# A change to a kernel

A Trainium2 kernel in Tile. Each change is traced through the code before it is run; then its result is given, and at the end why.

## The inputs

From the reference program:

~~~python
D_MODEL = 1024
BATCH = 1
SEQ = 1024
DEPTH = 1
D_MIX = D_MODEL
ML_HEADS = 4
ML_DH = 96
ML_W = ML_HEADS * ML_DH
ML_CHUNK = 64
ML_CONV = 4
SB_HEADS = 6
SB_DH = 64
SB_W = SB_HEADS * SB_DH
SB_BLOCK = 128
S5_GROUP_CH = 16
S5_W = D_MIX - ML_W - SB_W
S5_GROUPS = S5_W // S5_GROUP_CH
S5_STATE = 64
S5_DT_MIN = 1e-3
S5_DT_MAX = 1e-1
D_FF = 2816
FFN_CONV = 3
EPS = 1e-6
IN_WIDTHS = (2 * ML_W, ML_W, ML_W, 2 * ML_HEADS, SB_W, SB_W, SB_W, S5_W)
N_IN = 4 * ML_W + 2 * ML_HEADS + 3 * SB_W + S5_W
kernel_name = 'hymba_style_mlstm_stickbreak_s5_hybrid'
_first_inputs = setup_inputs
_narrow_inputs = setup_inputs
~~~

The reference program's inputs, by name, type and shape:

~~~text
x: float32 [1, 1024, 1024]
norm_mix_g: float32 [1, 1024]
w_in: float32 [1, 1024, 2952]
ml_conv_w: float32 [1, 4, 768]
ml_conv_b: float32 [1, 768]
ml_gate_b: float32 [1, 8]
ml_out_g: float32 [1, 4, 96]
sb_q_g: float32 [1, 64]
sb_k_g: float32 [1, 64]
sb_out_g: float32 [1, 6, 64]
s5_a_re: float32 [1, 16, 64]
s5_a_im: float32 [1, 16, 64]
s5_log_dt: float32 [1, 16]
s5_b_re: float32 [1, 16, 64, 16]
s5_b_im: float32 [1, 16, 64, 16]
s5_c_re: float32 [1, 16, 16, 64]
s5_c_im: float32 [1, 16, 16, 64]
s5_d: float32 [1, 16, 16]
s5_glu_w: float32 [1, 256, 256]
s5_glu_b: float32 [1, 256]
s5_out_g: float32 [1, 256]
w_out: float32 [1, 1024, 1024]
norm_ffn_g: float32 [1, 1024]
ffn_w_up: float32 [1, 1024, 5632]
ffn_conv_w: float32 [1, 3, 2816]
ffn_w_down: float32 [1, 2816, 1024]
~~~

## The kernel

This version passes the check below. Parts that the changes do not touch are left out, as marked.

~~~python
from contextlib import ExitStack
import numpy as np
import concourse.bacc as bacc
import concourse.bass as bass
import concourse.tile as tile
from concourse import mybir
from concourse.bass_utils import run_bass_kernel_spmd
F32 = mybir.dt.float32
F32R = mybir.dt.float32r
BF16 = mybir.dt.bfloat16
I32 = mybir.dt.int32
AF = mybir.ActivationFunctionType
ALU = mybir.AluOpType
AX = mybir.AxisListType
PSUM = bass.MemoryType.PSUM
DRAM = bass.MemoryType.DRAM
P = 128
T = 1024
NT = T // P
D = 1024
KD = D // P
EPS = 1e-6
NEG = -1e30
MLH, MLD = 4, 96
SBH, SBD = 6, 64
S5G, S5H, S5P = 16, 16, 64
CH = 8
NCH = T // CH
FF = 2816
# ... lines 30 to 36 stand in the diff
AHEAD, BEHIND = 3, 2
PREP_AT = 2
MIX_ORDER = (3, 4, 5, 6, 7, 0, 1, 2)
RELU_ACT = (1, 3, 5, 7)
COPY_ACT = range(9)
O_QK, O_V, O_O, O_IF, O_SQ, O_SK, O_SV, O_U = 0, 768, 1152, 1536, 1544, 1928, 2312, 2696
PRM = {}
_n = 0
for _name, _w in (
    ("gmix", KD), ("gffn", KD), ("mlg", 3), ("sbg", 3), ("s5g", 2), ("glub", 2),
    ("convw", 24), ("convb", 6), ("gateb", 8), ("qg", 1), ("kg", 1), ("fconv", NF * 3),
):
    PRM[_name] = (_n, _n + _w)
    _n += _w
NPRM = _n
P5 = {}
_n = 0
for _name, _w in (
    ("are", 8), ("aim", 8), ("ldt", 8), ("bre", 128), ("bim", 128), ("cre", 128), ("cim", 128),
    ("dd", 256),
):
    P5[_name] = (_n, _n + _w)
    _n += _w
NP5 = _n
CST = {}
_n = 0
for _name, _w in (
    ("ident", P), ("flip", P), ("sbmask", P), ("mlmask", P), ("last", P), ("triu", P), ("delta", 512),
# ... lines 65 to 67 left out
NCST = _n
def run(steps):
    for _ in steps:
        pass
class Kernel:
# ... lines 73 to 75 left out
    def pool(self, name, bufs=1, side=None, space=None, waits=None):
        st = ExitStack()
        self.open.append(st)
        kw = {} if space is None else {"space": space}
        if waits is not None:
            kw["reuse_waits"] = waits
        p = st.enter_context(self.tc.tile_pool(name=name, bufs=bufs, side=side, **kw))
        return st, p
# ... lines 84 to 87 left out
    def add(self, out, a, b, eng=None):
        self.tt(out, a, b, ALU.add, eng)
    def sub(self, out, a, b, eng=None):
        self.tt(out, a, b, ALU.subtract, eng)
    def ts(self, out, a, s1, op0, s2=None, op1=None, eng=None):
        kw = {} if op1 is None else {"op1": op1}
        (eng or self.nc.vector).tensor_scalar(out=out, in0=a, scalar1=s1, scalar2=s2, op0=op0, **kw)
    def stt(self, out, a, s, b, op0, op1):
        self.nc.vector.scalar_tensor_tensor(out=out, in0=a, scalar=s, in1=b, op0=op0, op1=op1)
    def act(self, out, a, f, bias=None, scale=None):
        kw = {}
        if bias is not None:
            kw["bias"] = bias
        if scale is not None:
            kw["scale"] = scale
        self.nc.scalar.activation(out=out, in_=a, func=f, **kw)
    def rsqrt(self, y, ss, v, t, mean, eps):
        self.ts(v, ss, mean, ALU.mult, eps, ALU.add)
        self.act(t, v, AF.Ln)
        self.act(y, t, AF.Exp, scale=-0.5)
        self.stt(t, y, -0.5, y, ALU.mult, ALU.mult)
        self.mul(t, t, v)
        self.stt(y, t, 1.5, y, ALU.add, ALU.mult)
    def wunit(self, src, n, eng=None, act=False):
        with self.tc.high_priority():
            return self.wunit_(src, n, eng, act=act)
    def wunit_(self, src, n, eng, step=512, act=False):
        nc = self.nc
        raw = self.wp.tile([P, 512], F32, tag="wr", name="wr", bufs=3)
        hi, lo = self.wtile("wh")
        for at in range(0, n, step):
# ... lines 119 to 123 left out
    def wgroup(self, src, eng=None, act=False):
        return [self.wunit(src[kp], 512, eng, act) for kp in range(4)]
    def mm3(self, ps, pairs):
        run(self.mm3_steps(ps, pairs))
    def mm3_steps(self, ps, pairs, n=0, of=None):
        last = (of or 3 * len(pairs)) - 1
        for (lh, ll), (rh, rl) in pairs:
            for l, r in ((lh, rh), (lh, rl), (ll, rh)):
                self.nc.tensor.matmul(out=ps, lhsT=l, rhs=r, start=n == 0, stop=n == last)
                n += 1
            yield 3 * max(0.107, ps.shape[-1] * 0.000422)
    def tok_major(self, group, N, src, evict, per=2):
        run(self.tok_units(group, N, src, evict, per))
    def tok_units(self, group, N, src, evict, per=2):
        for t in range(NT):
            ps = self.pj.tile([P, 512], F32, tag="pj", name="pj")
            pairs = []
            for k in range(KD):
                kp, k2 = divmod(k, per)
                tsl = slice(t * P, (t + 1) * P)
                csl = slice(k2 * N, (k2 + 1) * N)
                pairs.append(
                    ((src[k][0][:, tsl], src[k][1][:, tsl]), (group[kp][0][:, csl], group[kp][1][:, csl]))
                )
            yield from self.mm3_steps(ps[:, :N], pairs)
            evict(t, ps[:, :N])
    def feat_pairs(self, group, m, half, src, ks=range(KD)):
        pairs = []
        hs = slice(half * 512, half * 512 + 512)
        for k in ks:
            kp, k2 = divmod(k, 2)
            csl = slice(k2 * 256 + m * P, k2 * 256 + (m + 1) * P)
            pairs.append(
                ((group[kp][0][:, csl], group[kp][1][:, csl]), (src[k][0][:, hs], src[k][1][:, hs]))
            )
        return pairs
    def feat_units(self, group, src, evict, ks=range(KD)):
        for m in range(2):
            for half in range(2):
                ps = self.pj.tile([P, 512], F32, tag="pj", name="pj")
                yield from self.mm3_steps(ps, self.feat_pairs(group, m, half, src, ks))
                evict(m, half, ps)
    def spend(self, fill, cost):
        self.due += cost
        while self.due > 0:
            got = next(fill, None)
            if got is None:
                return
            self.due -= got
    def rstd_rows(self, S, col, R, tmp_pool, mean):
        nc = self.nc
        ps = self.tr.tile([P, 512], F32, tag="tr", name="tr")
        for t in range(NT):
            nc.tensor.matmul(out=ps[:, t:t + 1], lhsT=S[:, t * P:(t + 1) * P], rhs=self.ones[:, 0:1], start=True, stop=True)
        v = tmp_pool.tile([P, NT], F32, tag="rs_v", name="rs_v")
        t_ = tmp_pool.tile([P, NT], F32, tag="rs_t", name="rs_t")
        self.rsqrt(col, ps[:, :NT], v, t_, mean, EPS)
        yield
        ps = self.tr.tile([P, 512], F32, tag="tr", name="tr")
        nc.tensor.transpose(out=ps[0:NT, 0:P], in_=col, identity=self.ident)
        row = tmp_pool.tile([NT, P], F32, tag="rs_r", name="rs_r")
        nc.scalar.copy(out=row, in_=ps[0:NT, 0:P])
        rd = self.dram.tile([1, T], F32, name="rd")
        nc.sync.dma_start(out=rd.rearrange("o (t p) -> (o t) p", p=P), in_=row)
        nc.sync.dma_start(out=R, in_=rd.broadcast_to([P, T]))
    def run(self):
        nc, a = self.nc, self.a
        L, Rt = "left", "right"
        st_c, cp = self.pool("const", side=L)
        st_w, self.wp = self.pool("wst", side=L)
        st_h, hp = self.pool("hT", side=L)
        st_d, self.dram = self.pool("dram", space=DRAM)
        st_tr, self.tr = self.pool("tr", bufs=2, space=PSUM)
        st_pj, self.pj = self.pool("pj", bufs=2, space=PSUM)
        st_pz, self.pz = self.pool("pz", bufs=3, space=PSUM)
# ... lines 199 to 205 stand in the diff
        self.ident, self.flip, self.last, self.triu = C("ident"), C("flip"), C("last"), C("triu")
        self.delta = C("delta")
        self.ones = cp.tile([P, P], F32, name="ones")
        nc.vector.memset(self.ones, 1.0)
        self.identb = cp.tile([P, P], BF16, name="identb")
        self.sbmask = cp.tile([P, P], BF16, name="sbmask")
        self.mlmask = cp.tile([P, P], BF16, name="mlmask")
        self.R = cp.tile([P, T], F32, name="R")
        self.col = cp.tile([P, NT], F32, name="col")
        hT = [(hp.tile([P, T], F32R, name=f"hh{k}"), hp.tile([P, T], F32R, name=f"hl{k}")) for k in range(KD)]
        self.hT = hT
        h5 = keep.tile([P, 2, T], F32, name="h5")
        self.h5 = [h5[:, m, :] for m in range(2)]
        self.yg = h5.rearrange("p m (g c) -> p (m g) c", c=NCH)
        self.sbv_all = keep.tile([P, NT, SBH * SBD], F32, name="sbv")
        self.sbv = sbv = [self.sbv_all[:, j, :] for j in range(NT)]
        self.gz = keep.tile([P, NT, 8], F32, name="gz")
        st_e, ep = self.pool("s5", side=Rt)
        p5 = ep.tile([P, NP5], F32, name="p5")
        st_x, xp = self.pool("xst", side=L)
        S2 = ep.tile([P, 2, T], F32, tag="AB", name="S2")
        S = [S2[:, i, :] for i in range(2)]
        ugroup = []
        gm = self.prm("gmix")
        self.act(self.col, self.ones[:, 0:NT], AF.Square)
        self.qg8 = cp.tile([P, 1], F32, name="qg8")
        for k in range(KD):
            xk = xp.tile([P, T], F32, tag="xk", name="xk", bufs=KD)
            cuts = [slice(0, T)] if k else [slice(0, 512), slice(512, T)]
            for c in cuts:
                nc.sync.dma_start(out=xk[:, c], in_=a["xT"][k][:, c])
                if k == 0 and c.start == 0:
                    nc.sync.dma_start(out=prm, in_=a["prm"])
                    ugroup.append(self.wunit_(a["w_u"][0], 512, None, 256, True))
            if k and k % 2 == 0:
                ugroup.append(self.wunit_(a["w_u"][k // 2], 512, None, act=True))
            if k == 1:
                nc.sync.dma_start(out=p5, in_=a["p5"])
            if k == 5:
                nc.sync.dma_start(out=cst, in_=a["cst"])
            for c in cuts:
                self.act(hT[k][0][:, c], xk[:, c], AF.Copy, scale=gm[:, k:k + 1])
                self.stt(hT[k][1][:, c], xk[:, c], gm[:, k:k + 1], hT[k][0][:, c].bitcast(F32), ALU.mult, ALU.subtract)
            if k < 2:
                self.act(S[k], xk, AF.Square)
            else:
                sq = ep.tile([P, T], F32, tag="CD"[k % 2], name="sq")
                self.act(sq, xk, AF.Square)
                self.add(S[k % 2], S[k % 2], sq)
        self.add(S[0], S[0], S[1])
        self.ts(self.qg8, self.prm("qg"), SBD ** -0.5, ALU.mult)
        NV = SBH * SBD
        vgroup = []
        for k in range(KD):
            raw = self.wp.tile([P, 512], F32, tag="wr", name="wr", bufs=3)
            nc.sync.dma_start(out=raw[:, :NV + 8], in_=a["w_vg"][k])
            w = xp.tile([P, 2, 512], F32, tag="xk", name="wvg", bufs=KD)
            hi, lo = (w[:, i, :NV + 8].bitcast(F32R) for i in range(2))
            nc.scalar.copy(out=hi, in_=raw[:, :NV + 8])
            self.sub(lo, raw[:, :NV + 8], hi.bitcast(F32))
            vgroup.append((hi, lo))
# ... lines 267 to 271 left out
        for m in range(2):
            for half in range(2):
                pool, tag = (self.pv, "pv") if (m, half) == (1, 1) else (self.pz, "pz")
                ups[m, half] = pool.tile([P, 512], F32, tag=tag, name="ups")
        for k in range(KD):
# ... lines 277 to 287 left out
        for _ in range(6 * KD):
# ... lines 289 to 327 left out
        st_g, gp = self.pool("mlg", side=Rt)
# ... lines 329 to 331 left out
        st_g.close()
        st_b, bp = self.pool("mlb", side=Rt)
# ... lines 334 to 338 left out
        for c, _ in enumerate(self.ml_chunks(bp)):
# ... lines 340 to 353 left out
        st_b.close()
        st_m.close()
# ... lines 356 to 358 left out
    def mix_parts(self, st_h):
        nc = self.nc
        st_h.close()
        self.st_mx, mx = self.pool("mix", side="left")
        self.mix = mix = [(mx.tile([P, T], F32R, name=f"mh{k}"), mx.tile([P, T], F32R, name=f"ml{k}")) for k in range(KD)]
        def turned(k):
            src = [self.sg[:, t, :] for t in range(NT)] if k < 3 else self.sbv
            gain = self.prm("mlg" if k < 3 else "sbg")[:, k % 3:k % 3 + 1]
            hi, lo = mix[k]
            for half in range(2):
                cols = slice(half * 512, half * 512 + 512)
                ps = self.tr.tile([P, 512], F32, tag="tr", name="tr")
                for q in range(4):
                    nc.tensor.transpose(out=ps[:, q * P:(q + 1) * P], in_=src[half * 4 + q][:, (k % 3) * P:(k % 3 + 1) * P], identity=self.ident)
                self.act(hi[:, cols], ps, AF.Copy, scale=gain)
                self.stt(lo[:, cols], ps, gain, hi[:, cols].bitcast(F32), ALU.mult, ALU.subtract)
# ... lines 375 to 377 left out
        yield "S5"
        for m in range(2):
            hi, lo = (x.rearrange("p (c j) -> p j c", j=CH) for x in mix[6 + m])
            src = self.h5[m].rearrange("p (j c) -> p j c", j=CH)
            nc.scalar.copy(out=hi, in_=src)
            self.sub(lo, src, hi.bitcast(F32))
        yield "mLSTM"
        for k in range(3):
            turned(k)
    def mixed(self, st_r):
        nc, a = self.nc, self.a
        mix = self.mix
        for st in st_r:
            st.close()
        _, self.wq = self.pool("wst2", side="right", waits="tile")
        self.st_ha, hp = self.pool("ha", side="right", waits="tile")
        pair = lambda pool, n: [(pool.tile([P, HT], F32R, name=f"{n}h{k}"), pool.tile([P, HT], F32R, name=f"{n}l{k}")) for k in range(4)]
        self.B = {n: pair(hp, n) for n in ("b11", "b21")}
        self.st_x2, xp = self.pool("x2", side="right", waits="tile")
        self.x2 = x2 = [[xp.tile([P, HT], F32, name=f"x2_{k}_{half}") for half in range(2)] for k in range(KD)]
        self.xd = self.dram.tile([KD, P, T], F32, name="xd")
        st_y, yp = self.pool("x2t", side="right", waits="tile")
        halves = (slice(0, HT), slice(HT, T))
# ... lines 401 to 407 stand in the diff
            nc.sync.dma_start(out=self.xd[n][:, hs], in_=x)
# ... lines 409 to 423 stand in the diff
            for half in range(2):
                for m in range(2):
                    if n == 0:
                        pool, tag = (self.pj, "pj") if half == 0 else (self.pz, "pz")
                        first[m, half] = pool.tile([P, 512], F32, tag=tag, name="first")
                    run(self.mm3_steps(first[m, half], self.feat_pairs(g, m, half, mix, ks), n, 24))
                    if n:
                        evict(m, half, first[m, half])
        for half in range(2):
            for p in range(1, 4):
                g = [self.wpart(a["w_out"][p][kp], ("wh", "wx")[p % 2]) for kp in range(4)]
                for m in range(2):
# ... lines 436 to 447 stand in the diff
            self.B[n] = pair(hp, n)
    def norm(self, k, half):
        x = self.x2[k][half]
        self.stt(x, x, self.prm("gffn")[:, k:k + 1], self.R[:, half * HT:half * HT + HT], ALU.mult, ALU.mult)
        return x
    def split(self, parts, x):
        hi, lo = parts
        self.nc.scalar.copy(out=hi, in_=x)
        self.sub(lo, x, hi.bitcast(F32))
    def wtile(self, tag):
        pool, lt, n = (self.wp, "wl", 6) if tag == "wh" else (self.wq, "wy", 4)
        return pool.tile([P, 512], F32R, tag=tag, name=tag, bufs=n), pool.tile([P, 512], F32R, tag=lt, name=lt, bufs=n)
    def wpart(self, src, tag):
        raw = self.wp.tile([P, 512], F32, tag="wr", name="wr", bufs=3)
        self.nc.sync.dma_start(out=raw, in_=src)
        w = self.wtile(tag)
        self.split(w, raw)
        return w
    def combos(self):
        x2, B = self.x2, self.B
        for k in range(4):
            b11, b12, b21, b22 = x2[k][0], self.norm(k, 1), x2[4 + k][0], self.norm(4 + k, 1)
            self.sub(b11, b12, b11)
            t2 = self.wq.tile([P, HT], F32, tag="ss", name="t2", bufs=3)
            self.sub(t2, b22, b11)
            self.split(B["t2"][k], t2)
            self.sub(b21, b21, t2)
        yield
        for k in range(4):
            b12, b22 = x2[k][1], x2[4 + k][1]
            self.sub(b12, b22, b12)
            self.split(B["t3"][k], b12)
        for n, half, at in (("t1", 0, 0), ("t4", 0, 4), ("b22", 1, 4)):
            for k in range(4):
                self.split(B[n][k], x2[at + k][half])
    def ffn(self):
# ... lines 484 to 494 stand in the diff
            self.split(w, x)
            return w
        def load(f, at):
            pool, tag, c = ((self.wp, "wr", 3), (wq, "wv", 2), (wq, "wt", 2))[min(at, 2)]
            r = pool.tile([P, 512], F32, tag=tag, name=tag, bufs=c)
            nc.sync.dma_start(out=r, in_=a["w_up"][f][at])
            return r
        def gate_row(f, split=True):
            raw = [load(f, at) for at in range(2)]
            return raw, {n: parts(x, "wx") for n, x in ((1, raw[0]), (2, raw[1]))} if split else {}
        def others(f, raw, w):
            (a11, a12), a21, a22 = raw, load(f, 2), load(f, 3)
            s1, s2, s3 = (wq.tile([P, 512], F32, tag="ss", name="ss", bufs=3) for _ in range(3))
# ... lines 508 to 516 stand in the diff
            return w
        def product(ps, w, b, more=False):
            n = 0
            for k in range(4):
                (rh, rl), lh, ll = B[b][k], *(x[:, k * P:(k + 1) * P] for x in w)
                for l, r in ((lh, rh), (lh, rl), (ll, rh)):
                    nc.tensor.matmul(out=ps, lhsT=l, rhs=r, start=n == 0 and not more, stop=n == 11, skip_group_check=more)
                    n += 1
        st_fa, fa = self.pool("ffa", side="left", waits="tile")
        half_tile = lambda n, c: fa.tile([P, HT], F32, tag=n, name=n, bufs=c)
        kept = {f: self.dram.tile([2, P, HT], F32, name=f"kept{f}") for f in range(NPRE)}
        begun = {}
        def keep(f, i):
            if i == 1:
                begun[f] = bank("w"), gate_row(f)[1]
            pw, w = begun[f]
            product(pw, w[i], ("b11", "b21")[i - 1], i == 2)
            s = half_tile("p1", 4)
# ... lines 535 to 540 stand in the diff
            keep(f, 2)
        combos = self.combos()
        next(combos)
        ws = others(0, *gate_row(0, False))
        run(combos)
        self.st_x2.close()
        st_fb, fb = self.pool("ffb", side="right", waits="tile")
        gs = [fb.tile([P, T + 2], F32, name=f"gs{i}") for i in range(2)]
        for pad in gs:
# ... lines 550 to 557 stand in the diff
                nc.sync.dma_start(out=pad[:, 2:2 + HT], in_=kept[f][1])
            else:
# ... lines 560 to 579 stand in the diff
            self.act(c, pad[:, 0:T], AF.Copy, scale=cw[:, f, 0:1])
            for i in range(1, 3):
# ... lines 582 to 589 stand in the diff
                ws = others(after, *gate_row(after, after not in kept))
# ... lines 591 to 632 stand in the diff
        cb = self.prm("convb")
        for p in ps:
            g = self.wgroup(self.a["w_qk"][p], self.nc.gpsimd)
            raws = {}
            def evict(m2, half, ps):
                m = 2 * p + m2
                raw = qp.tile([P, HT + 3], F32, tag="raw", name="raw", bufs=2)
                if half == 0:
                    nc.vector.memset(raw[:, 0:3], 0.0)
                else:
                    nc.vector.tensor_copy(out=raw[:, 0:3], in_=raws[m2][:, HT:HT + 3])
                raws[m2] = raw
                at = half * HT
                self.mul(raw[:, 3:HT + 3], ps, self.R[:, at:at + HT])
                acc = qp.tile([P, HT], F32, tag="cacc", name="cacc", bufs=2)
                self.act(acc, raw[:, 0:HT], AF.Identity, scale=cw[:, m, 0:1], bias=cb[:, m:m + 1])
                for i in range(1, 4):
                    self.stt(acc, raw[:, i:i + HT], cw[:, m, i:i + 1], acc, ALU.mult, ALU.add)
                nc.sync.dma_start(out=self.qkd[m * P:(m + 1) * P, at:at + HT], in_=acc)
            yield from self.feat_units(g, self.hT, evict)
    def ml_load(self, mp):
        self.qk = [mp.tile([MLD, T], F32, name=f"qk{h}") for h in range(8)]
        for h in range(8):
            self.nc.sync.dma_start(out=self.qk[h], in_=self.qkd[h * MLD:(h + 1) * MLD, :])
            self.act(self.qk[h], self.qk[h], AF.Silu)
    def ml_gates(self, mp, gp):
# ... lines 659 to 664 left out
        self.act(l, l, AF.Exp, scale=-1.0)
        self.act(l, l, AF.Ln, bias=1.0)
        self.ts(lf, fg, 0.0, ALU.min)
        self.sub(lf, lf, l)
        nc.vector.tensor_copy(out=it, in_=ig)
        b = sm("gb")
        ps = self.tr.tile([P, 512], F32, tag="tr", name="tr")
# ... lines 672 to 674 left out
        for n, src in (("lfr", lf), ("itr", it)):
            rows[n] = gp.tile([MLH, T], F32, name=n)
            for half in range(2):
                ps = self.tr.tile([P, 512], F32, tag="tr", name="tr")
                for q in range(4):
                    nc.tensor.transpose(out=ps[0:MLH, q * P:(q + 1) * P], in_=src[:, half * 4 + q, :], identity=self.ident)
# ... lines 681 to 684 left out
        ps = self.tr.tile([P, 512], F32, tag="tr", name="tr")
# ... lines 686 to 689 left out
        ps = self.tr.tile([P, 512], F32, tag="tr", name="tr")
        nc.tensor.matmul(out=ps[:, 0:32], lhsT=self.last, rhs=flat(m), start=True, stop=True)
        nc.vector.tensor_copy(out=flat(ml), in_=ps[:, 0:32])
        ps = self.tr.tile([P, 512], F32, tag="tr", name="tr")
        nc.tensor.matmul(out=ps[:, 0:32], lhsT=self.last, rhs=flat(b), start=True, stop=True)
# ... lines 695 to 700 left out
        self.sub(av, it, b)
        self.stt(bmv, b, -0.5 * float(np.log(MLD)), m, ALU.add, ALU.subtract)
        for at, src in ((0, av), (64, bmv)):
            hi, lo = ab[:, :, at:at + 4], ab[:, :, at + 32:at + 36]
            nc.vector.tensor_copy(out=hi.bitcast(F32R), in_=src)
# ... lines 706 to 709 left out
        self.act(self.em, m, AF.Exp, scale=-1.0)
# ... lines 711 to 715 left out
        self.al = mp.tile([100, NT, P], F32R, name="al")
# ... lines 717 to 719 left out
        for at in (64, 96):
            nc.gpsimd.memset(ones[at:at + 4], 1.0)
        for half in range(2):
            ps = self.tr.tile([P, 512], F32, tag="tr", name="tr")
# ... lines 724 to 731 left out
    def ml_vo(self, ps):
        nc = self.nc
        def put(p):
            def f(t, ps):
                o0, vcols = 0, (256, 128, 0)[p]
                lo = 256 * p
                if vcols:
                    hh, d = divmod(lo, MLD)
                    at = 0
                    while at < vcols:
                        hh, d = divmod(lo + at, MLD)
                        n = min(MLD - d, vcols - at)
                        self.act(self.vt[t][:, hh, d:d + n], ps[:, at:at + n], AF.Copy, scale=self.col[:, t:t + 1])
                        at += n
                if vcols < 256:
                    n = 256 - vcols
                    o0 = (0, 0, 128)[p]
                    sg = self.sg[:, t, o0:o0 + n]
                    self.act(sg, ps[:, vcols:256], AF.Copy, scale=self.col[:, t:t + 1])
            return f
# ... lines 752 to 754 left out
    def ml_chunks(self, mp):
# ... lines 756 to 759 left out
        for c in range(NT):
# ... lines 761 to 768 left out
            pe = self.pz.tile([P, MLH, P], F32, tag="pz", name="pz")
# ... lines 770 to 773 left out
            pss = self.pz.tile([P, MLH, P], F32, tag="pz", name="pz")
# ... lines 775 to 777 left out
            pn = self.pv.tile([P, 512], F32, tag="pv", name="pv")
# ... lines 779 to 784 left out
                pi = self.pz.tile([P, 512], F32, tag="pz", name="pz")
# ... lines 786 to 793 left out
            dn, s2, fv, ft, fr = sm("dn"), sm("s2"), sm("mfv"), sm("mft"), sm("mfr")
# ... lines 795 to 800 left out
            sq = mp.tile([P, MLH, MLD], F32, tag="msq", name="msq", bufs=2)
# ... lines 802 to 809 left out
            pk = self.tr.tile([P, 512], F32, tag="tr", name="tr")
# ... lines 811 to 814 left out
            pc = self.tr.tile([P, 512], F32, tag="tr", name="tr")
# ... lines 816 to 827 left out
    def sb_proj(self, p):
# ... lines 829 to 833 left out
        def evict(t, ps):
            self.act(zq[t], ps, AF.Copy, scale=self.col[:, t:t + 1])
            sq = zp.tile([P, 256], F32, tag="zsq", name="zsq")
            if early:
                self.act(sq, ps, AF.Square, scale=self.col[:, t:t + 1])
            else:
                self.mul(sq, zq[t], zq[t], nc.gpsimd)
            nc.vector.tensor_reduce(out=ss[:, t, :], in_=sq.rearrange("p (h d) -> p h d", h=4), axis=AX.X, op=ALU.add)
# ... lines 842 to 844 left out
        t_ = zp.tile([P, NT, 4], F32, tag="ft", name="ft")
# ... lines 846 to 855 left out
    def sb_prep(self, h):
# ... lines 857 to 860 left out
        ring, tag = (self.tr, "tr") if h else (self.pz, "pz")
        for half, c in ((1, 0), (0, 1), (0, 0), (1, 1)):
            hs = slice(half * 512, half * 512 + 512)
            at = c * 256 + h % 2 * P
            ps = ring.tile([P, 512], F32, tag=tag, name=tag)
            for q in range(4):
                t = half * 4 + q
                src = self.zn[7 - t if c else t][:, at:at + P]
# ... lines 869 to 913 left out
        for at, (i, b) in enumerate(blocks):
# ... lines 915 to 918 left out
        z = self.pz.tile([P, 512], F32, tag="pz", name="pz")
        for i, b, at, m in segs:
# ... lines 921 to 931 left out
        self.act(l, l, AF.Exp, scale=-1.0)
# ... lines 933 to 937 left out
        for i, b, at, m in segs:
# ... lines 939 to 949 left out
        ps = self.tr.tile([P, 512], F32, tag="tr", name="tr")
# ... lines 951 to 953 left out
        (nc.scalar.copy if n in COPY_ACT else nc.vector.tensor_copy)(out=aT, in_=ps)
# ... lines 955 to 959 left out
            self.sb_out = self.pv.tile([P, NT, SBD], F32, tag="pv", name="pv")
        out = self.sb_out
        for i, b, at, m in segs:
# ... lines 963 to 968 left out
    def sb_norm(self, sp):
        nc = self.nc
        ss = sp.tile([P, NT, SBH], F32, name="hss")
        for t in range(NT):
            sq = sp.tile([P, SBH * SBD], F32, tag="hsq", name="hsq", bufs=2)
            self.mul(sq, self.sbv[t], self.sbv[t], nc.gpsimd)
            nc.vector.tensor_reduce(out=ss[:, t, :], in_=sq.rearrange("p (h d) -> p h d", h=SBH), axis=AX.X, op=ALU.add)
        fac, v_, t_ = (sp.tile([P, NT, SBH], F32, name=n) for n in ("hfac", "hfv", "hft"))
# ... lines 977 to 1008 left out
    def cmul(self, outr, outi, ar, ai, br, bi, t1, t2, eng=None):
# ... lines 1010 to 1020 left out
    def powers(self, ep, x, top):
        n = 1
        while n < top:
            m = min(n, top - n)
            shp = list(x.shape[:-1]) + [m]
            t1, t2 = (ep.tile([P, 2, 8, 32], F32, tag=tag, name="pw")[:, :, :, 0:min(m, 32)] for tag in ("va", "vb"))
# ... lines 1027 to 1031 left out
    def s5_prep(self, ep, p5):
        nc, a = self.nc, self.a
        NP = 8
        gp = nc.gpsimd
        Q = lambda n: p5[:, P5[n][0]:P5[n][1]]
# ... lines 1037 to 1041 left out
        dt, _ = self.exp_acc(ep, Q("ldt"), NP, "ed", False)
# ... lines 1043 to 1045 left out
        th = sm("th")
# ... lines 1047 to 1056 left out
        sn, s2, cm1, cs = sm("sn"), sm("s2"), sm("cm1"), sm("cs")
        self.act(sn, th, AF.Sin)
        self.act(s2, th, AF.Sin, scale=0.5)
# ... lines 1060 to 1063 left out
        t1, t2 = ep.tile([P, 2, NP], F32, name="q1"), ep.tile([P, 2, NP], F32, name="q2")
# ... lines 1065 to 1086 left out
        u1, u2 = ep.tile([P, 2, NP, 16], F32, tag="va", name="u1"), ep.tile([P, 2, NP, 16], F32, tag="vb", name="u2")
# ... lines 1088 to 1107 left out
        for i in range(3):
            to = (w, w, W2[:, :, :, 1])[i]
# ... lines 1110 to 1127 left out
    def s5_mats(self, ep, Wr, Wi, r8, Zr, Zi, H, br, bi, dd):
        nc = self.nc
        NP = 8
# ... lines 1131 to 1133 left out
        for src, dst in ((Zr, Mr), (Zi, Mi)):
            for q4 in range(2):
                ps = self.tr.tile([P, 512], F32, tag="tr", name="tr")
# ... lines 1137 to 1145 left out
            ps = self.tr.tile([P, 512], F32, tag="tr", name="tr")
# ... lines 1147 to 1158 left out
    def s5_main(self, ep, Wr, Wi, r8, Mr, Mi, H, Kg):
        nc, a = self.nc, self.a
        NP = 8
# ... lines 1162 to 1164 left out
        for j in range(CH):
            src = self.ud.rearrange("m (g h) (j c) -> j h (m g) c", g=8, j=CH)[j]
# ... lines 1167 to 1171 left out
                ps[c] = self.tr.tile([P, 512], F32, tag="tr", name="tr")
# ... lines 1173 to 1219 left out
                ps = self.tr.tile([P, 512], F32, tag="tr", name="tr")
# ... lines 1221 to 1232 left out
    def s5_tail(self, tp, yd):
        nc = self.nc
        gw = self.wp.tile([P, 2, 256], F32, tag="wr", name="wr", bufs=3)
# ... lines 1236 to 1240 left out
        for half in range(2):
            hs = slice(half * 512, half * 512 + 512)
            for m in range(2):
                ps = self.tr.tile([P, 512], F32, tag="tr", name="tr")
                for k in range(2):
                    nc.tensor.matmul(out=ps, lhsT=gw[:, k, m * P:(m + 1) * P], rhs=y[k][:, hs], start=k == 0, stop=k == 1)
                self.act(sg[:, m, hs], ps, AF.Identity, bias=self.prm("glub")[:, m:m + 1])
        yield
        self.act(sg, sg, AF.Sigmoid)
        for m in range(2):
            self.mul(y[m], sg[:, m], y[m])
            self.act(sg[:, m], y[m], AF.Square)
        yield
        for half in range(2):
            hs = slice(half * 512, half * 512 + 512)
            ps = self.tr.tile([P, 512], F32, tag="tr", name="tr")
            for m in range(2):
                nc.tensor.matmul(out=ps, lhsT=self.ones, rhs=sg[:, m, hs], start=m == 0, stop=m == 1)
            v, t_ = sg[:, 0, hs], sg[:, 1, hs]
            self.rsqrt(self.R[:, hs], ps, v, t_, 1.0 / 256, EPS)
            yield
        for m in range(2):
            self.stt(y[m], y[m], self.prm("s5g")[:, m:m + 1], self.R, ALU.mult, ALU.mult)
TABLE_SET = {AF.Exp: 6, AF.Ln: 6, AF.Sin: 9, AF.Gelu_apprx_tanh: 11, AF.Sigmoid: 2, AF.Silu: 18}
def place_tables(nc):
    n, have = 0, None
    for block in nc.main_func.blocks:
        todo = block.instructions
        at = 0
        while at < len(todo):
            ins = todo[at]
            need = TABLE_SET.get(ins.func) if isinstance(ins, mybir.InstActivation) else None
            if need is not None and need != have:
# ... lines 1274 to 1278 left out
def _pack(w, cols):
    w = w[:, cols]
    n = w.shape[1]
    return np.ascontiguousarray(w.reshape(4, 2, P, n).transpose(0, 2, 1, 3).reshape(4, P, 2 * n))
def _r(lo, n):
    return list(range(lo, lo + n))
def _constants():
    c = np.zeros((P, NCST), np.float32)
    i = np.arange(P)
    put = lambda n, v: c.__setitem__((slice(0, v.shape[0]), slice(CST[n][0], CST[n][0] + v.shape[1])), v)
    put("ident", np.eye(P, dtype=np.float32))
    put("flip", np.eye(P, dtype=np.float32)[::-1])
    put("sbmask", np.where(i[:, None] + i[None, :] <= P - 1, np.float32(NEG), np.float32(0)))
    put("mlmask", np.where(i[:, None] > i[None, :], np.float32(NEG), np.float32(0)))
    last = np.zeros((P, P), np.float32)
    last[P - 1] = 1
    put("last", last)
    put("triu", (i[:, None] <= i[None, :]).astype(np.float32))
    dl = np.zeros((100, 4, P), np.float32)
    for h in range(4):
        dl[h::32, h] = 1
    put("delta", dl.reshape(100, 512))
    return c
def host(inputs):
    x = {k: np.asarray(v) for k, v in inputs.items()}
    f = np.float32
    o = {}
    o["xT"] = np.ascontiguousarray(x["x"][0].T).reshape(KD, P, T)
    w = x["w_in"][0]
    o["w_u"] = _pack(w, _r(O_U, 256))
    o["w_vg"] = np.ascontiguousarray(w[:, _r(O_SV, SBH * SBD) + _r(O_IF, 8)].reshape(KD, P, SBH * SBD + 8))
    o["w_sqk"] = np.stack([_pack(w, _r(O_SQ + 128 * p, 128) + _r(O_SK + 128 * p, 128)) for p in range(3)])
    o["w_qk"] = np.stack([_pack(w, _r(O_QK + 256 * p, 256)) for p in range(3)])
    o["w_vo"] = np.stack([_pack(w, _r(O_V + 256 * p, 256)) for p in range(3)])
# ... lines 1313 to 1322 stand in the diff
        prm[:v.shape[0], PRM[n][0]:PRM[n][1]] = v
    cols = lambda v, n: v.reshape(n, P).T
    put("gmix", cols(x["norm_mix_g"][0], KD))
    put("gffn", cols(x["norm_ffn_g"][0], KD))
    put("mlg", cols(x["ml_out_g"][0].reshape(-1), 3))
    put("sbg", cols(x["sb_out_g"][0].reshape(-1), 3))
    put("s5g", cols(x["s5_out_g"][0], 2))
    put("glub", cols(x["s5_glu_b"][0], 2))
    put("convw", x["ml_conv_w"][0].T.reshape(6, P, 4).transpose(1, 0, 2))
    put("convb", cols(x["ml_conv_b"][0], 6))
    put("gateb", np.broadcast_to(x["ml_gate_b"][0], (P, 8)))
    put("qg", np.concatenate([x["sb_q_g"][0]] * 2)[:, None])
    put("kg", np.concatenate([x["sb_k_g"][0]] * 2)[:, None])
    put("fconv", x["ffn_conv_w"][0].T.reshape(NF, P, 3).transpose(1, 0, 2))
    o["prm"] = prm
    p5 = np.zeros((P, NP5), f)
    def put5(n, v):
        p5[:v.shape[0], P5[n][0]:P5[n][1]] = v.reshape(v.shape[0], -1)
    st = lambda v: v.reshape((8, P) + v.shape[2:]).swapaxes(0, 1)
    put5("are", st(x["s5_a_re"][0]))
    put5("aim", st(x["s5_a_im"][0]))
    put5("ldt", st(np.broadcast_to(x["s5_log_dt"][0][:, None], (S5G, S5P))))
    put5("bre", st(x["s5_b_re"][0]))
# ... lines 1346 to 1348 left out
    dd = np.zeros((16, S5G, 16), f)
# ... lines 1350 to 1352 left out
    o["w_glu"] = np.ascontiguousarray(x["s5_glu_w"][0].reshape(2, P, 256).transpose(1, 0, 2))
    o["p5"] = p5
    o["cst"] = _constants()
    return o
def build(tc, aps):
    with ExitStack() as ctx:
        k = Kernel(ctx, tc, aps)
        k.run()
        for st in reversed(k.open):
            st.close()
def kernel(**inputs):
# ... lines 1364 to 1366 left out
    aps["out"] = nc.dram_tensor("out", (KD, P, T), F32, kind="ExternalOutput").ap()
# ... lines 1368 to 1371 left out
    return np.ascontiguousarray(r.results[0]["out"].reshape(D, T).T).reshape(1, T, D)
~~~

## The check

Each version is built for the chip and then run in the instruction-level simulator with its race detector on. The run must end, and the outputs must be finite and agree with the reference within bounds. A version can fail by a data race, a semaphore race, a deadlock, NaN or inf, wrong values, a read of memory that it has not written, or a refusal by the build. The simulator fills memory that was never written with NaN and refuses most reads of bytes that still belong to an earlier tile. Tile gives a tile its slot at its first write; tiles of one tag take their slots in the order in which the code first writes them, while other ready work may be reordered; a deadlock over slots is found when the kernel is built.

## Change 1, to the kernel above

~~~diff
--- before.py
+++ after.py
@@ -30,7 +30,6 @@
 NF = FF // P
 HT = T // 2
 NPRE = 10
-GROUPS = [range(f, min(f + 4, NF)) for f in range(0, NF, 4)]
 VO_FIRST, VO_EACH = 19.0, 3.4
 GATE_AT = 6
 FILL = (3, 1.65, 4)
@@ -199,7 +198,7 @@
         st_pv, self.pv = self.pool("pv", bufs=1, space=PSUM)
         self.st_psum = st_pv, st_pz, st_pj, st_tr
         st_k, keep = self.pool("keep", side=Rt)
-        cst = cp.tile([P, NCST], F32, name="cst")
+        cst = keep.tile([P, NCST], F32, name="cst")
         prm = cp.tile([P, NPRM], F32, name="prm")
         self.prm = lambda n: prm[:, PRM[n][0]:PRM[n][1]]
         C = lambda n: cst[:, CST[n][0]:CST[n][1]]
@@ -401,7 +400,7 @@
         S = [yp.tile([P, HT], F32, name=f"S2_{half}") for half in range(2)]
         def evict(n, half, ps):
             hs = halves[half]
-            res = yp.tile([P, HT], F32, tag="res", name="res", bufs=3)
+            res = yp.tile([P, HT], F32, tag="res", name="res", bufs=4)
             nc.sync.dma_start(out=res, in_=a["xT"][n][:, hs])
             x = x2[n][half]
             self.add(x, ps, res)
@@ -409,15 +408,13 @@
             if n == 0:
                 self.act(S[half], x, AF.Square)
             else:
-                sq = yp.tile([P, HT], F32, tag="sq2", name="sq2", bufs=2)
-                self.act(sq, x, AF.Square)
-                self.add(S[half], S[half], sq)
-        def scale(half):
+                self.act(res, x, AF.Square)
+                self.add(S[half], S[half], res)
+        def scale(half, ps):
             hs = halves[half]
-            ps = self.tr.tile([P, 512], F32, tag="tr", name="tr")
             nc.tensor.matmul(out=ps, lhsT=self.ones, rhs=S[half], start=True, stop=True)
-            v, t_ = (yp.tile([P, HT], F32, tag=n, name=n) for n in ("rs_v", "rs_t"))
-            self.rsqrt(self.R[:, hs], ps, v, t_, 1.0 / D, EPS)
+            t_ = yp.tile([P, HT], F32, tag="res", name="rs_t", bufs=4)
+            self.rsqrt(self.R[:, hs], ps, S[half], t_, 1.0 / D, EPS)
         g = self.wgroup(a["w_out"][0])
         first = {}
         for ks, n in ((MIX_ORDER[:5], 0), (MIX_ORDER[5:], 15)):
@@ -436,12 +433,12 @@
                     ps = self.pj.tile([P, 512], F32, tag="pj", name="pj")
                     self.mm3(ps, self.feat_pairs(g, m, half, mix, MIX_ORDER))
                     evict(2 * p + m, half, ps)
-            scale(half)
             if half == 0:
+                scale(half, self.tr.tile([P, 512], F32, tag="tr", name="tr"))
                 for n, at in (("b11", 0), ("b21", 4)):
                     for k in range(4):
                         self.split(self.B[n][k], self.norm(at + k, 0))
-        st_y.close()
+        self.last_scale = lambda ps: (scale(1, ps), st_y.close())
         self.st_mx.close()
         self.st_hb, hp = self.pool("hb", side="left", waits="tile")
         for n in ("t2", "t3", "t1", "t4", "b22"):
@@ -484,11 +481,13 @@
         nc, a = self.nc, self.a
         for st in self.st_psum:
             st.close()
-        banks = {n: self.pool(f"p{n}", bufs=c, space=PSUM, waits="tile") for n, c in (("v", 2), ("z", 2), ("w", 4))}
-        bank = lambda n: banks[n][1].tile([P, 512], F32, tag=f"p{n}", name=f"p{n}")
+        _, banks = self.pool("banks", bufs=8, space=PSUM, waits="tile")
+        bank = lambda n: banks.tile([P, 512], F32, tag="p", name=f"p{n}")
         cw = self.prm("fconv").rearrange("p (m i) -> p m i", i=3)
         wq, B = self.wq, self.B
-        ad = self.dram.tile([NF, P, T], F32, name="ad")
+        NPAIR = NF // 2
+        order = [f for x in zip(range(NPRE), range(NPRE, 2 * NPRE)) for f in x] + list(range(2 * NPRE, NF))
+        bd = self.dram.tile([NPAIR, 3, P, T], F32, name="bd")
         t1, t2 = slice(0, HT), slice(HT, T)
         def parts(x, tag):
             w = self.wtile(tag)
@@ -508,9 +507,9 @@
             self.add(s1, a21, a22)
             self.sub(s2, s1, a11)
             w[6] = parts(s2, "wh")
+            w[5] = parts(s1, "wh")
             self.sub(s3, a11, a21)
             w[7] = parts(s3, "wh")
-            w[5] = parts(s1, "wh")
             w[4] = parts(a22, "wh")
             self.sub(s2, a12, s2)
             w[3] = parts(s2, "wh")
@@ -535,6 +534,7 @@
             nc.scalar.copy(out=s, in_=pw)
             nc.sync.dma_start(out=kept[f][i - 1], in_=s)
         keep(0, 1)
+        self.last_scale(bank("s"))
         for f in range(NPRE):
             if f + 1 < NPRE:
                 keep(f + 1, 1)
@@ -550,8 +550,7 @@
             nc.vector.memset(pad[:, 0:2], 0.0)
         def up(f, w):
             pad = gs[f % 2]
-            tv = fb.tile([P, T], F32, tag="tv", name="tv", bufs=2)
-            pv, pz = bank("v"), bank("z")
+            tv = fb.tile([P, T], F32, tag="tv", name="tv", bufs=3)
             p1, u2, u3 = half_tile("p1", 4), fb.tile([P, HT], F32, tag="u2", name="u2"), fb.tile([P, HT], F32, tag="u3", name="u3")
             if f in kept:
                 nc.sync.dma_start(out=p1, in_=kept[f][0])
@@ -560,20 +559,21 @@
                 pw = bank("w")
                 product(pw, w[1], "b11")
                 nc.scalar.copy(out=p1, in_=pw)
+            pv = bank("v")
             product(pv, w[6], "t2")
             self.add(u2, pv, p1)
             if f not in kept:
                 product(pw, w[2], "b21", True)
                 nc.scalar.copy(out=pad[:, 2:2 + HT], in_=pw)
-            else:
-                product(pz, w[5], "t1")
-            product(pv, w[7], "t3", True)
-            self.add(u3, pv, p1)
-            if f not in kept:
-                product(pz, w[5], "t1")
+            pz = bank("z")
+            product(pz, w[5], "t1")
+            pv = bank("v")
+            product(pv, w[7], "t3")
+            self.add(u3, pv, u2)
             self.add(tv[:, t2], pz, u3)
-            product(pv, w[4], "t4", True)
-            self.add(tv[:, t1], pv, p1)
+            pv = bank("v")
+            product(pv, w[4], "t4")
+            self.add(tv[:, t1], pv, u3)
             product(pz, w[3], "b22", True)
             self.add(pad[:, 2 + HT:2 + T], pz, u2)
             c = fb.tile([P, T], F32, tag="cv", name="cv", bufs=2)
@@ -582,8 +582,18 @@
                 self.stt(c, pad[:, i:i + T], cw[:, f, i:i + 1], c, ALU.mult, ALU.add)
             self.act(c, c, AF.Silu)
             self.mul(tv, c, tv)
-            nc.sync.dma_start(out=ad[f], in_=tv)
-        order = [f for x in zip(range(NPRE), range(NPRE, 2 * NPRE)) for f in x] + list(range(2 * NPRE, NF))
+            at, second = divmod(order.index(f), 2)
+            if not second:
+                self.first = tv
+                return
+            one = self.first
+            nc.sync.dma_start(out=bd[at, 0], in_=tv)
+            ts = fb.tile([P, T], F32, tag="ts", name="ts")
+            self.sub(ts[:, t1], tv[:, t2], one[:, t2])
+            self.sub(one[:, t2], one[:, t2], one[:, t1])
+            self.sub(ts[:, t2], tv[:, t2], one[:, t2])
+            nc.sync.dma_start(out=bd[at, 1], in_=one)
+            nc.sync.dma_start(out=bd[at, 2], in_=ts)
         for f, after in zip(order, order[1:] + [None]):
             this = ws
             if after is not None:
@@ -591,42 +601,105 @@
             up(f, this)
         for st in (st_fb, self.st_ha, st_fa, self.st_hb):
             st.close()
-        st_d1, d1 = self.pool("ffd1", side="right", waits="tile")
-        st_d2, d2 = self.pool("ffd2", side="left", waits="tile")
-        x2 = []
-        ring = ("w", "v", "w", "z")
-        seq = 0
-        for g, fs in enumerate(GROUPS):
-            pool = (d1, d2)[g % 2]
-            acts = []
-            for i, f in enumerate(fs):
-                hi, lo = (pool.tile([P, T], F32R, tag=f"{n}{i}", name=n) for n in ("ah", "al"))
-                for hs in (t1, t2):
-                    r = self.wp.tile([P, 512], F32, tag="wr", name="wr", bufs=3)
-                    nc.sync.dma_start(out=r, in_=ad[f][:, hs])
-                    self.split((hi[:, hs], lo[:, hs]), r)
-                acts.append((hi, lo))
-            end = g == len(GROUPS) - 1
-            for n in range(KD):
-                w = len(fs) * P
-                pool, tag, c = ((wq, "wv", 2), (wq, "wt", 2))[n % 2]
-                r = pool.tile([P, 512], F32, tag=tag, name=tag, bufs=c)
-                nc.sync.dma_start(out=r[:, :w], in_=a["w_dn"][g][n][:, :w])
-                wd = [x[:, :w] for x in self.wtile(("wh", "wx")[n % 2])]
-                self.split(wd, r[:, :w])
-                if g == 0:
-                    x2.append(d2.tile([P, T], F32, name=f"x2_{n}"))
-                    nc.sync.dma_start(out=x2[n], in_=self.xd[n])
-                cuts = (t1, t2)
-                if end and n == KD - 1:
-                    cuts = (t1, slice(512, 768), slice(768, 1024))
-                for cols in cuts:
-                    ps = bank(ring[seq % 4])[:, :cols.stop - cols.start]
-                    seq += 1
-                    self.mm3(ps, [(tuple(x[:, i * P:(i + 1) * P] for x in wd), tuple(x[:, cols] for x in acts[i])) for i in range(len(fs))])
-                    self.add(x2[n][:, cols], ps, x2[n][:, cols])
-                    if end:
-                        nc.sync.dma_start(out=a["out"][n][:, cols], in_=x2[n][:, cols])
+        _, dt = self.pool("ffdt", side="right", waits="tile")
+        _, dx = self.pool("ffdx", side="right", waits="tile")
+        _, dk = self.pool("ffdk", side="left", waits="tile")
+        halves = (t1, t2)
+        operand = {"b21": (0, t1), "b22": (0, t2), "b11": (1, t1), "t1": (1, t2), "t3": (2, t1), "t2": (2, t2)}
+        held = {n: [dk.tile([P, HT], F32, name=f"{n}_{k}") for k in range(NPAIR)] for n in ("a11", "s1", "s2")}
+        x = {rc: [dx.tile([P, HT], F32, name=f"x{rc}{m}") for m in range(4)] for rc in ((0, 0), (1, 1), (0, 1), (1, 0))}
+        u2, u3 = ([dx.tile([P, HT], F32, name=f"{n}{m}") for m in range(4)] for n in ("v2", "v3"))
+        def fetch(n, k):
+            at, cols = operand[n]
+            r = dt.tile([P, HT], F32, tag="tr", name="tr", bufs=4)
+            nc.sync.dma_start(out=r, in_=bd[k, at][:, cols])
+            return r
+        def tokens(n, k):
+            r = fetch("b21" if n == "t4" else n, k)
+            if n == "t4":
+                self.sub(r, r, fetch("t2", k))
+            w = tuple(dt.tile([P, HT], F32R, tag=t, name=t, bufs=6) for t in ("th", "tl"))
+            self.split(w, r)
+            return w
+        def block(r, c, k, to=None):
+            if to is None:
+                tag = ("wv", "wt")[c]
+                to = wq.tile([P, 512], F32, tag=tag, name=tag, bufs=2)
+            nc.sync.dma_start(out=to, in_=a["w_dn"][order[2 * k + c]][:, r * 512:r * 512 + 512])
+            return to
+        def weights(p, k):
+            a11, s1, s2 = (held[n][k] for n in ("a11", "s1", "s2"))
+            if p == 1:
+                src = block(0, 0, k, a11)
+            elif p == 6:
+                self.add(s1, block(1, 0, k), block(1, 1, k))
+                self.sub(s2, s1, a11)
+                src = s2
+            elif p == 7:
+                src = block(1, 0, k)
+                self.sub(src, a11, src)
+            elif p == 5:
+                src = s1
+            elif p == 4:
+                src = block(1, 1, k)
+            else:
+                src = block(0, 1, k)
+                if p == 3:
+                    self.sub(src, src, s2)
+            return parts(src, "wh")
+        def evict(p, m, ps, cols=slice(0, HT)):
+            def more(rc, src):
+                t = x[rc][m]
+                self.add(t[:, cols], src, t[:, cols])
+            def out(r, c):
+                nc.sync.dma_start(out=a["out"][r * 4 + m][:, c * HT + cols.start:c * HT + cols.stop], in_=x[r, c][m][:, cols])
+            if p == 1:
+                nc.scalar.copy(out=u2[m], in_=ps)
+                more((0, 0), ps)
+            elif p == 6:
+                self.add(u2[m], ps, u2[m])
+            elif p == 7:
+                self.add(u3[m], ps, u2[m])
+            elif p == 5:
+                more((1, 1), ps)
+                more((0, 1), ps)
+                more((1, 1), u3[m])
+                more((0, 1), u2[m])
+                out(1, 1)
+            elif p == 4:
+                more((1, 0), ps)
+                more((1, 0), u3[m])
+                out(1, 0)
+            elif p == 3:
+                more((0, 1), ps)
+                out(0, 1)
+            else:
+                more((0, 0), ps)
+                out(0, 0)
+        def accumulate(ps, k, m, w, b, cols=slice(0, HT)):
+            (wh, wl), (bh, bl) = (tuple(v[:, m * P:(m + 1) * P] for v in w), tuple(v[:, cols] for v in b))
+            for n, (l, r) in enumerate(((wh, bh), (wh, bl), (wl, bh))):
+                nc.tensor.matmul(out=ps, lhsT=l, rhs=r, start=k == 0 and n == 0, stop=k == NPAIR - 1 and n == 2)
+        for p, n in ((1, "b11"), (6, "t2"), (7, "t3"), (5, "t1"), (4, "t4"), (3, "b22"), (2, "b21")):
+            ps = [bank("d") for _ in range(4)]
+            last = p == 2
+            ends = []
+            for k in range(NPAIR):
+                w, b = weights(p, k), tokens(n, k)
+                if p == 1 and k >= NPAIR - 4:
+                    for rc in [list(x)[k - NPAIR + 4]]:
+                        for m in range(4):
+                            nc.sync.dma_start(out=x[rc][m], in_=self.xd[rc[0] * 4 + m][:, halves[rc[1]]])
+                if last and k >= NPAIR - 5:
+                    ends.append((k, w, b))
+                    continue
+                for m in range(4):
+                    accumulate(ps[m], k, m, w, b)
+            for m in range(4):
+                for cols in (slice(0, 256), slice(256, 512)) if last and m == 3 else (slice(0, HT),):
+                    for k, w, b in ends:
+                        accumulate(ps[m][:, cols], k, m, w, b, cols)
+                    evict(p, m, ps[m][:, cols], cols)
     def ml_qk(self, qp, ps):
         nc = self.nc
         cw = self.prm("convw").rearrange("p (m i) -> p m i", m=6)
@@ -1313,10 +1386,7 @@
     o["w_out"] = np.stack([_pack(x["w_out"][0], _r(256 * p, 256)) for p in range(4)])
     wu = x["ffn_w_up"][0].reshape(2, 4, P, 2, NF, P)
     o["w_up"] = np.ascontiguousarray(wu.transpose(4, 3, 0, 2, 1, 5)).reshape(NF, 4, P, 512)
-    wd = x["ffn_w_down"][0].reshape(NF, P, KD, P)
-    o["w_dn"] = np.zeros((len(GROUPS), KD, P, 512), f)
-    for g, fs in enumerate(GROUPS):
-        o["w_dn"][g][:, :, :len(fs) * P] = wd[fs.start:fs.stop].transpose(2, 1, 0, 3).reshape(KD, P, -1)
+    o["w_dn"] = np.ascontiguousarray(x["ffn_w_down"][0].reshape(NF, P, D))
     prm = np.zeros((P, NPRM), f)
     def put(n, v):
         v = np.asarray(v, f).reshape(v.shape[0], -1)
~~~

### Trace

1. The diff in order.
   - `GROUPS` is dropped.
   - `cst` moves from `cp` (left) to `keep` (right).
   - In `mixed`, `res` goes from 3 to 4 buffers. Tags `sq2`, `rs_v` and `rs_t` go: squares land in `res`, and `S[half]` serves as `v`.
   - `scale(1)` and `st_y.close()` move into `self.last_scale`.
   - PSUM becomes one ring `p` of 8 banks.
   - DRAM `ad` becomes `bd` [11, 3, P, T].
   - `w[5]` is made before `w[7]`.
   - `self.last_scale(bank("s"))` runs after `keep(0, 1)`.
   - `up` uses separate `pv` banks, `tv` has 3 buffers, and a pair step with `ts` is added.
   - The down projection becomes seven products with pools `ffdt`, `ffdx` and `ffdk`.
   - `w_dn` is now [22, P, D].

2. `cst` in `keep`. `keep` is opened on the line before, so the name exists. Later users of `ident` in the printed lines are `turned` and earlier code. `mixed` and `ffn` read only `ones`, `prm` and `R`, all in `cp`. Which pools `st_r` holds is left out. Nothing printed reads `cst` after `mixed`.

3. `scale`. The matmul reads `S[half]`, then `ts(v, ss, ...)` overwrites it from `ps`. That is a tracked WAR, and `S[half]` has no later reader. In `evict`, `res` is read by `add` before the Square rewrites it. `R[:, HT:]` is first read by `norm(k, 1)` in `combos`, after `last_scale`. The values hold.

4. Pool order. The right side holds wst2, ha, x2, x2t, with x2t on top when `last_scale` closes it. x2 closes later. LIFO order is kept.

5. Space at that moment. Which pools are open together? `hb` is opened and its tiles named at the end of `mixed`. `st_fa, fa = self.pool("ffa", ...)` comes before `keep(0, 1)`, and x2t closes only after it. In bytes per partition:
   - const: prm 132·4 = 528, ones 512, three bf16 masks 768, R 4096, col 32, qg8 4, giving 5940.
   - wst: wr 3, wh 6, wl 6 tiles of 2048, giving 30720.
   - hb: 5 names·4·2·2048 = 81920.
   - ffa: p1 4·2048 = 8192.
   - wst2: wx 4, wy 4, wv 2, wt 2, ss 3, giving 30720.
   - ha: 2·4·2·2048 = 32768.
   - x2: 16·2048 = 32768.
   - x2t: S 4096 + res 8192 = 12288.
   
   The sum is 235316. The Trainium skill's SBUF page gives 224 KiB active, or 229376 bytes. The excess is 5940 bytes.

6. Is that accounting consistent with the passing version? There x2t was closed before hb opened. The peak was const 11060 + 30720 + 81920 + 8192 + 30720 + 32768 + 32768 = 228148, which is under 229376. It is above the 208 KiB left after descriptor scratch, so the full reserve behind that figure evidently is not charged in this build. The ceiling is therefore between 228148 and 229376.

7. Could lazy slots save it? `keep(0, 1)` itself runs `s = half_tile("p1", 4)` and `nc.scalar.copy(out=s, in_=pw)`, so ffa is in use while x2t is live. The tiles of hb are not yet written. If space were taken tile by tile, the moment would fit. If pools are stacked by side with full extents, ffa spans 118580 to 126772 and x2t begins at 229376 − 108544 = 120832. These overlap. Since wst2 gains tags after `ha` sits above it, full extents for pools are the natural reading.

8. The fb phase. gs 8208 + tv 12288 + u2/u3 4096 + cv 8192 + ts 4096 = 36880. With const 5940, wst 30720, hb 81920, ffa 8192, wst2 30720 and ha 32768 the total is 227140, which fits. The down phase has dk 33·2048 = 67584, dt (4+6+6)·2048 = 32768, dx (16+8)·2048 = 49152, plus 5940 + 61440, for 216884. It fits.

9. `up` values. u2 = P6+P1, u3 = P7+u2, `tv[t2]` = P5+u3, `tv[t1]` = P4+u3, and pad = P5+P3+u2. These equal the old sums. Banks: at most pw, pv, pz, pv, pv, five of 8. Does the wh ring of 6 lock with five weights made ahead? Next w6 takes the sixth slot, and each later one waits for the products in order 6, 5, 7, 4, 3. These match the write order, and the `pv` products now need no eviction between, so it drains.

10. Pairs. `order` has 22 entries and 11 pairs. For the first pair (0, 10), `one` holds b11|b12. ts[t1] = b22−b12 = t3, one[t2] = b12−b11 = t1, ts[t2] = b22−t1 = t2. The `operand` table agrees. `tv` with 3 slots holds `one`, `tv` and the next.

11. Down products. s1 = a21+a22, s2 = s1−a11, s3 = a11−a21, s4 = a12−s2, t4 = b21−t2. C22 = P5+U3, C12 = P5+U2+P3, C21 = P4+U3, C11 = P1+P2, as `evict` writes them. `x` is loaded at k = 7..10, before the evictions of p = 1. For p = 2, five held pairs (k = 6..10) fit six-deep rings wh/wl and th/tl. The split at m = 3 starts at k = 0 over the whole bank, so no second start clears bits. Four banks per product, two generations in 8.

12. Weighing. Values, rings and banks all close. The one fault found is capacity: x2t now stays open beside hb and ffa, 5940 bytes over 224 KiB by full pool extents. Only per-tile placement would escape it. The forecast is that the build refuses the kernel for lack of SBUF space, with a pass as the main alternative.

Verdict before the run: the build refuses it (chance of passing: 45 in 100).

### Result

The version was refused by the build.

~~~text
ValueError: Not enough space for pool "ffa" with 8 kb per partition, max_allocated=0 in MemoryType.SB. There was 1 kb per partition left
  Pool allocated at kernel.py:81
  line 1439, in kernel: build(tc, aps)
  line 1432, in build: st.close()
~~~

## Why change 1 failed

Another version passed the same check. Against the failing version:

~~~diff
--- before.py
+++ after.py
@@ -521,8 +521,6 @@
                 for l, r in ((lh, rh), (lh, rl), (ll, rh)):
                     nc.tensor.matmul(out=ps, lhsT=l, rhs=r, start=n == 0 and not more, stop=n == 11, skip_group_check=more)
                     n += 1
-        st_fa, fa = self.pool("ffa", side="left", waits="tile")
-        half_tile = lambda n, c: fa.tile([P, HT], F32, tag=n, name=n, bufs=c)
         kept = {f: self.dram.tile([2, P, HT], F32, name=f"kept{f}") for f in range(NPRE)}
         begun = {}
         def keep(f, i):
@@ -530,15 +528,22 @@
                 begun[f] = bank("w"), gate_row(f)[1]
             pw, w = begun[f]
             product(pw, w[i], ("b11", "b21")[i - 1], i == 2)
+        def put(f, i):
+            pw = begun[f][0]
             s = half_tile("p1", 4)
             nc.scalar.copy(out=s, in_=pw)
             nc.sync.dma_start(out=kept[f][i - 1], in_=s)
         keep(0, 1)
         self.last_scale(bank("s"))
+        st_fa, fa = self.pool("ffa", side="left", waits="tile")
+        half_tile = lambda n, c: fa.tile([P, HT], F32, tag=n, name=n, bufs=c)
+        put(0, 1)
         for f in range(NPRE):
             if f + 1 < NPRE:
                 keep(f + 1, 1)
+                put(f + 1, 1)
             keep(f, 2)
+            put(f, 2)
         combos = self.combos()
         next(combos)
         ws = others(0, *gate_row(0, False))
@@ -676,10 +681,10 @@
             else:
                 more((0, 0), ps)
                 out(0, 0)
-        def accumulate(ps, k, m, w, b, cols=slice(0, HT)):
+        def accumulate(ps, k, m, w, b, cols=slice(0, HT), closed=False):
             (wh, wl), (bh, bl) = (tuple(v[:, m * P:(m + 1) * P] for v in w), tuple(v[:, cols] for v in b))
             for n, (l, r) in enumerate(((wh, bh), (wh, bl), (wl, bh))):
-                nc.tensor.matmul(out=ps, lhsT=l, rhs=r, start=k == 0 and n == 0, stop=k == NPAIR - 1 and n == 2)
+                nc.tensor.matmul(out=ps, lhsT=l, rhs=r, start=k == 0 and n == 0, stop=(closed or k == NPAIR - 1) and n == 2, skip_group_check=cols.stop - cols.start < HT)
         for p, n in ((1, "b11"), (6, "t2"), (7, "t3"), (5, "t1"), (4, "t4"), (3, "b22"), (2, "b21")):
             ps = [bank("d") for _ in range(4)]
             last = p == 2
@@ -694,7 +699,7 @@
                     ends.append((k, w, b))
                     continue
                 for m in range(4):
-                    accumulate(ps[m], k, m, w, b)
+                    accumulate(ps[m], k, m, w, b, closed=last and m == 3 and k == NPAIR - 6)
             for m in range(4):
                 for cols in (slice(0, 256), slice(256, 512)) if last and m == 3 else (slice(0, HT),):
                     for k, w, b in ends:
~~~

The refusal comes from pool lifetimes. `self.last_scale = lambda ps: (scale(1, ps), st_y.close())` keeps "x2t" open until `self.last_scale(bank("s"))`, but `st_fa, fa = self.pool("ffa", side="left", waits="tile")` comes before it.

Open bytes per partition before "ffa":
- const 5940
- wst 30720
- hb 81920
- wst2 30720
- ha 32768
- x2 32768
- x2t 12288

They sum to 227124. Of 229376 (224 KiB, the Trainium skill's SBUF page) 2252 remain, and `half_tile("p1", 4)` needs 8192. The message prints 1 kb left, so up to about 1.2 KB more is charged than printed lines give, likely padding or a slightly lower ceiling. The verdict does not depend on it. The tiles of "hb" have no writer yet, but the message charges the pool with its space.

In the passing kernel `st_y.close()` ran in `mixed`, before "hb" opened, so "x2t" never stood beside "ffa".

The repair splits `keep`. `product` stays, while `put` holds the `p1` copy and the DMA. `self.last_scale(bank("s"))` now precedes the "ffa" pool, giving 227124 − 12288 + 8192 = 223028. That removes the overlap, a cure.

The rule on the pool's extent comes from the message.

On a chip. The build refuses this version, so no program exists and nothing reaches a chip.

The trace in hindsight. The forecast was right. Steps 5 and 7 decided it; 235316 and the 5940 excess recount correctly. Step 7 rested on a guess, "the natural reading", which the message settles: the pool's full 8 kb is charged. Step 6's ceiling between 228148 and 229376 leaves 1024 to 2252 bytes over the printed sum, so 1 kb left agrees with its lower part as it stands, and with its top only if some further bytes are charged. Step 6 also counts `cst` as 5120. Step 11 tested only the `start` flag on the bank split at m = 3. The version that passes also adds `closed` and `skip_group_check` there, so the group opened over a whole bank and closed in halves was likely a second obstacle. The trace left it unasked; not run alone.

To carry over. When a change postpones a pool's close into a callback, add up the full extents of every pool open at each `self.pool` call between the old and the new close, including pools whose tiles are not yet written.
